# A change to a kernel

A Trainium2 kernel in raw Bass. Each change is traced through the code before it is run; then its result is given, and at the end why.

## The inputs

From the reference program:

~~~python
D_MODEL = 1024
BATCH = 1
SEQ = 256
DEPTH = 1
MIX_WIDTH = D_MODEL
ATTN_HEAD_DIM = 64
ATTN_WIDTH = MIX_WIDTH // 2
ATTN_HEADS = ATTN_WIDTH // ATTN_HEAD_DIM
RWKV_HEAD_DIM = 64
RWKV_WIDTH = MIX_WIDTH - ATTN_WIDTH
RWKV_HEADS = RWKV_WIDTH // RWKV_HEAD_DIM
DILATED_PATTERNS = ((128, 1), (512, 4), (2048, 16))
ATTN_BLOCK = 128
DECAY_LORA = 64
ICLR_LORA = 64
GATE_LORA = 128
N_EXPERTS = 32
TOP_K = 4
D_FF = D_MODEL
SWIGLU_LIMIT = 7.0
SWIGLU_ALPHA = 1.702
MOE_BLOCK = 256
RMS_EPS = 1e-5
GN_EPS = 64e-5
SHIFT_WIDTH = 3 * RWKV_WIDTH + DECAY_LORA + ICLR_LORA + GATE_LORA
IN_WIDTH = 3 * ATTN_WIDTH + SHIFT_WIDTH
kernel_name = "hybrid_dilated_attn_rwkv7_moe"
F32 = jnp.float32
_drawn_inputs = setup_inputs
def setup_inputs(seed: int = 0) -> dict:
    key = jax.random.key(seed)
    ks = jax.random.split(key, 24)
    L = DEPTH
    nrm = lambda k, shape, scale: jax.random.normal(k, shape, F32) * scale
    return {
        "x": nrm(ks[0], (BATCH, SEQ, D_MODEL), 1.0),
        "norm_mix_g": 1.0 + nrm(ks[1], (L, D_MODEL), 0.02),
        "w_in": nrm(ks[2], (L, D_MODEL, IN_WIDTH), D_MODEL ** -0.5),
        "shift_mu": jax.random.uniform(ks[3], (L, SHIFT_WIDTH), F32, 0.2, 0.8),
        "decay_w0": -0.6 + nrm(ks[4], (L, RWKV_WIDTH), 0.3),
        "w_decay_up": nrm(ks[5], (L, DECAY_LORA, RWKV_WIDTH), 0.1),
        "iclr_a0": nrm(ks[6], (L, RWKV_WIDTH), 0.1),
        "w_iclr_up": nrm(ks[7], (L, ICLR_LORA, RWKV_WIDTH), 0.1),
        "w_gate_lr_up": nrm(ks[8], (L, GATE_LORA, RWKV_WIDTH), GATE_LORA ** -0.5),
        "k_k": 0.85 + nrm(ks[9], (L, RWKV_WIDTH), 0.02),
        "k_a": 1.0 + nrm(ks[10], (L, RWKV_WIDTH), 0.02),
        "r_k": nrm(ks[11], (L, RWKV_HEADS, RWKV_HEAD_DIM), 0.1),
        "gn_w": 1.0 + nrm(ks[12], (L, RWKV_WIDTH), 0.02),
        "gn_b": nrm(ks[13], (L, RWKV_WIDTH), 0.01),
        "w_out": nrm(ks[14], (L, MIX_WIDTH, D_MODEL), MIX_WIDTH ** -0.5),
        "norm_ffn_g": 1.0 + nrm(ks[15], (L, D_MODEL), 0.02),
        "w_router": nrm(ks[16], (L, D_MODEL, N_EXPERTS), D_MODEL ** -0.5),
        "b_router": nrm(ks[17], (L, N_EXPERTS), 0.01),
        "w_gate_up": nrm(ks[18], (L, N_EXPERTS, D_MODEL, 2 * D_FF), D_MODEL ** -0.5),
        "b_gate_up": nrm(ks[19], (L, N_EXPERTS, 2 * D_FF), 0.01),
        "w_down": nrm(ks[20], (L, N_EXPERTS, D_FF, D_MODEL), D_FF ** -0.5),
        "b_down": nrm(ks[21], (L, N_EXPERTS, D_MODEL), 0.01),
        "norm_final_g": 1.0 + nrm(ks[22], (D_MODEL,), 0.02),
    }
def setup_inputs(seed=0):
    import zlib
    import numpy as np
    out = dict(_drawn_inputs(seed))
    spreads = {}
    factors = {'k_k': 6.081, 'b_gate_up': 8.0, 'b_down': 8.0, 'norm_final_g': 2.819}
    for name, (base, spread) in spreads.items():
        noise = np.random.default_rng([zlib.crc32(name.encode()), seed]).standard_normal(out[name].shape)
        drawn = base * np.exp(spread * noise) if base else spread * noise
        out[name] = __import__('jax').numpy.asarray(drawn.astype(out[name].dtype))
    for name, factor in factors.items():
        out[name] = (out[name] * factor).astype(out[name].dtype)
    return out
~~~

## The kernel

This version passes the check below. Parts that the changes do not touch are left out, as marked.

~~~python
from contextlib import ExitStack
import numpy as np
import concourse.bass as bass
from concourse import mybir
F32 = mybir.dt.float32
BF16 = mybir.dt.bfloat16
I32 = mybir.dt.int32
U32 = mybir.dt.uint32
ALU = mybir.AluOpType
ACT = mybir.ActivationFunctionType
AX = mybir.AxisListType
P = 128
D = 1024
SEQ = 256
NT = SEQ // P
KT = D // P
# ... lines 17 to 19 left out
H = 8
FT = RW // P
# ... lines 22 to 26 left out
E = 32
TOPK = 4
FF = 1024
SLOTS = 64
EXTRA = 16
ITEMS = E + EXTRA
# ... lines 33 to 46 left out
C_IOTA2, C_TRI, C_ONE, C_IOTA32, C_ECOL, C_J = 0, 128, 256, 384, 416, 417
C_B = 440
def shape_constants():
# ... lines 50 to 67 left out
    bias = np.empty((P, H, SEQ), np.float32)
# ... lines 69 to 72 left out
    b[:, C_IOTA2:C_IOTA2 + P] = np.tile(np.arange(SLOTS), 2)
# ... lines 74 to 79 left out
def program(nc, x, g_mix, w_in, mu, w0, w_dec, a0, w_icl, w_gat, k_k, k_a, r_k, gn_w, gn_b, w_out, g_ffn, w_router,
            b_router, w_gu, b_gu, w_dn, b_dn, g_fin, const_a, const_bias, const_b, out):
    with ExitStack() as ctx:
# ... lines 83 to 87 left out
        resid = sb("resid", [P, NT, D])
        arena = sb("arena", [P, 12, 1024])
        attn = sb("attn", [P, 3, 1024])
        stage = sb("stage", [P, 4, 1024])
        zpad = sb("zpad", [P, 2, 2, SEQ + 1])
        lora = sb("lora", [P, 2, SEQ])
        mixT = sb("mixT", [P, KT, SEQ])
        ca = sb("ca", [P, C_A])
        cb = sb("cb", [P, C_B])
# ... lines 97 to 99 left out
        gffn = sb("gffn", [P, KT])
        st = sb("st", [P, 96])
        wrt = sb("wrt", [P, KT, E])
        brt = sb("brt", [P, E])
        bank = [ctx.enter_context(nc.psum_tensor(f"bank{i}", [P, 512], F32)) for i in range(8)]
        y_bank = [bank[i] for i in (6, 7, 0, 1)]
# ... lines 106 to 115 left out
        def blk(i, n=1):
            return arena[:, i:i + n, :].rearrange("p b c -> p (b c)")
        def tiles(ap):
            return ap.rearrange("p (f t) -> p f t", t=SEQ)
        B_R, B_S, B_I, B_X, B_KK, B_G, B_C, B_AR, B_A, B_K, B_V = 0, 1, 2, 3, 4, 5, 6, 7, 9, 10, 11
# ... lines 121 to 125 left out
        kkT = blk(B_KK)
        gT = blk(B_G)
        aT = blk(B_A)
        ar = blk(B_AR, 2).rearrange("p (f w t) -> p f w t", w=2, t=SEQ)
        xn = arena[:, B_R:B_R + 2, :]
# ... lines 131 to 158 left out
        gg = tiles(blk(B_X))
        yT = tiles(zpad[:, :, :, :].rearrange("p a b c -> p (a b c)")[:, 0:1024])
        tt = attn[:, 1, :].rearrange("p (c f j) -> p c f j", c=NCH, f=FT)
        state = attn[:, 2, :].rearrange("p (c f i) -> p c f i", c=NCH, f=FT)
# ... lines 163 to 168 stand in the diff
        gfin = stage[:, 2, :]
        xrem = arena[:, B_X:B_X + 2, :]
        yout = arena[:, B_R:B_R + 2, :]
        QB = 3 * D // 4
        braw = mflat[:, 2 * RW:2 * RW + QB]
        bpart = [sflat[:, o:o + QB // 2].bitcast(BF16) for o in (3072, 3072 + QB // 2, 2304)]
        bsp = blk(B_K, 2).bitcast(BF16)[:, 0:4 * QB].rearrange("p (q n) -> p q n", q=4)
# ... lines 176 to 178 left out
        m_p = mz[:, 4608:4672].bitcast(BF16).rearrange("p (t c) -> p t c", t=NT)
        m_sel = mz[:, 4672:4704].bitcast(BF16)
        rs = stage[:, 3, :]
        rint = sb("rint", [P, 80], I32)
        idx8 = sb("idx8", [P, NT, 8], U32)
        lg = rs[:, 0:64].rearrange("p (t e) -> p t e", t=NT)
# ... lines 185 to 190 left out
        gates = rs[:, 432:496].rearrange("p (t e) -> p t e", t=NT)
        slotv = rs[:, 496:560].rearrange("p (t e) -> p t e", t=NT)
        extra = rs[0:E, 560:563]
# ... lines 194 to 196 left out
        oh = rs[0:E, 584:584 + ITEMS]
        back = rs[0:E, 632:632 + ITEMS]
        colv = rs[:, 680:680 + 2 * (ITEMS + 2)].rearrange("p (t i) -> p t i", t=NT)
        gcol = rs[:, 780:780 + 2 * (ITEMS + 2)].rearrange("p (t i) -> p t i", t=NT)
        oh3 = sb("oh3", [P, ITEMS + 2], BF16)
        svT = mz[0:E, 512:1024].rearrange("p (w t) -> p w t", w=2)
        names = ("id_in gm_in ca_in vec_in wlo_in up_in bias_in cb_in wo_in braw_in route_in gfin_in out_done "
                 "v_chain a_chain p_chain xn_done xt_pe xt_done vt_pe vt_done proj_pe zcopy zshift zpad0 tanh_done sgd_done "
                 "dec_pe icl_pe gat_pe sdec_done sicl_done gat_done exps_done sq_done ss_pe nrm_done bprod_done bsum_pe "
                 "bonus_done tilde_done tok_pe tok_done s_pe s_max e_done en_done et_pe et_done pv_pe attn_done "
# ... lines 207 to 215 stand in the diff
        s_ring = [sem(f"ring_in{i}") for i in range(RING)]
        s_free = [sem(f"ring_free{i}") for i in range(RING)]
        block = ctx.enter_context(nc.Block())
        groups = [(t, q) for t in range(NT) for q in range(2)]
        VL = dict(mu=0, w0=14, a0=18, kk=22, ka=26, rk=30, gw=34, gb=38)
        def vec(name, f):
            c = VL[name] + f
            return vcol[:, c:c + 1]
# ... lines 224 to 228 left out
        def _(sp):
            for t in range(NT):
                sp.dma_start(resid[:, t, :], x[0, P * t:P * t + P, :]).then_inc(s_x[t], 16)
            sp.dma_start(ca[:, 0:P], const_a[:, 0:P]).then_inc(s["id_in"], 16)
            sp.dma_start(gmix[:, :], g_mix[0].rearrange("(p k) -> p k", k=KT)).then_inc(s["gm_in"], 16)
            sp.dma_start(wlo, w_in[0].rearrange("(p k) n -> p k n", k=KT)[:, :, 3 * AW + 3 * RW:IN_W]).then_inc(s["wlo_in"], 16)
            rows = [(mu[0], 14), (w0[0], FT), (a0[0], FT), (k_k[0], FT), (k_a[0], FT),
                    (r_k[0].rearrange("h j -> (h j)"), FT), (gn_w[0], FT), (gn_b[0], FT)]
            at = 0
            for src, n in rows:
                sp.dma_start(vrow[at:at + n, :], src.rearrange("(r c) -> r c", c=P)).then_inc(s["vec_in"], 16)
# ... lines 240 to 242 left out
            for c in range(RING):
                cols = slice(AW * order[c], AW * order[c] + AW)
                sp.dma_start(slot[c], w_in[0].rearrange("(p k) n -> p k n", k=KT)[:, :, cols]).then_inc(s_win[c], 16)
# ... lines 246 to 249 left out
            sp.dma_start(cb[:, :], const_b).then_inc(s["cb_in"], 16)
            sp.dma_start(gffn[:, :], g_ffn[0].rearrange("(p k) -> p k", k=KT)).then_inc(s["cb_in"], 16)
            sp.dma_start(wrt[:, :, :], w_router[0].rearrange("(p k) e -> p k e", k=KT)).then_inc(s["route_in"], 16)
            sp.dma_start(brt[:, :], b_router[0:1, :].to_broadcast([P, E])).then_inc(s["route_in"], 16)
# ... lines 254 to 260 left out
            sp.wait_ge(s["bsplit_done"], 1)
            sp.wait_ge(s["tok_pe"], 8)
            sp.wait_ge(s["apart_done"], 4)
            sp.wait_ge(s["bonus_done"], 1)
            for part in range(3):
                for q in range(4):
                    sp.dma_start(bsp[E * part:E * part + E, q, :], bpart[part][E * q:E * q + E, :]).then_inc(s["bsp_in"], 16)
# ... lines 268 to 272 left out
            sp.dma_start(gfin, g_fin.unsqueeze(0).to_broadcast([P, D])).then_inc(s["gfin_in"], 16)
            sp.wait_ge(s["wo_pe"], 4)
            for c in (4, 5):
                sp.dma_start(ring[:, c, :], expert_chunk(0, c)).then_inc(s_ring[c], 16)
            sp.wait_ge(s["items_done"], 1)
            n_items = sp.value_load(rint[0:1, ITEMS:ITEMS + 1], min_val=E, max_val=ITEMS)
            with sp.Fori(1, n_items) as i:
                e = sp.value_load(rint[0:1, bass.ds(i, 1)], min_val=0, max_val=E - 1)
                gu = w_gu[0, bass.ds(e, 1)].rearrange("e (p c t) n -> c p (e t n)", c=4, t=2)
                dn = w_dn[0, bass.ds(e, 1)].rearrange("e (h p t) n -> h p (e t n)", h=2, t=4)
# ... lines 283 to 298 stand in the diff
                        m = pe.transpose(to[2 * t + u][:, P * k:P * k + P], v[:, 4 * u + k, :], ident)
# ... lines 300 to 306 stand in the diff
            pe.wait_ge(s["vt_done"], 1)
            def project(u):
                if u >= 4:
                    pe.wait_ge(s["zcopy"], u - 3)
                if u == 0:
                    pe.wait_ge(s["wlo_in"], 16)
                else:
                    pe.wait_ge(s_win[(u - 1) // 2], 16)
                b = bank[u % 4]
                if u >= 11:
                    t = u - 11
                    for k in range(KT):
                        m = mm(b[:, :], xT[:, k, P * t:P * t + P], slot[5][:, k, :], k == 0, k == KT - 1)
                else:
                    w, c0 = (wlo, 0) if u == 0 else (slot[(u - 1) // 2], 2 * P * ((u - 1) % 2))
                    for j in range(2):
                        for k in range(KT):
                            m = mm(b[:, SEQ * j:SEQ * j + SEQ], w[:, k, c0 + P * j:c0 + P * j + P], xT[:, k, :],
                                   k == 0, k == KT - 1)
# ... lines 326 to 331 stand in the diff
                m = mm(bank[4 + f // 2][:, SEQ * (f % 2):SEQ * (f % 2) + SEQ], wlor_d[0:64, P * f:P * f + P], lora[0:64, 0, :])
                if f % 2:
                    m.then_inc(s["dec_pe"], 1)
            for f in range(FT):
# ... lines 336 to 342 stand in the diff
            for f in range(FT):
                m = mm(bank[4 + f // 2][:, SEQ * (f % 2):SEQ * (f % 2) + SEQ], wgt[:, P * f:P * f + P], lora[:, 1, :])
                if f % 2:
                    m.then_inc(s["gat_pe"], 1)
            for u in range(4, 7):
                project(u)
# ... lines 349 to 361 left out
            for n in range(8):
# ... lines 363 to 365 left out
                for f in range(FT):
                    src = (tiles(vT)[:, f, :], ar[:, f, 0, :], tiles(aT)[:, f, :], tiles(kT)[:, f, :])[arr]
# ... lines 368 to 412 left out
            pe.wait_ge(s["apart_done"], 4)
            def project_out(n, ks):
                t, half = n // 2, n % 2
                for k in ks:
                    m = mm(y_bank[n][:, :], mixT[:, k, P * t:P * t + P], wo[:, k, 512 * half:512 * half + 512], k == 0, k == KT - 1)
                return m
# ... lines 419 to 513 left out
                    m = mm(bank[1][hr, HD * f:HD * f + HD], state[hr, cc - 1, f, :], gg[hr, f, CH * cc:CH * cc + CH])
                m.then_inc(s["yp_pe"], 1)
            pe.wait_ge(s["y_done"], 3)
            yflat = yT.rearrange("p f t -> p (f t)")
# ... lines 518 to 531 stand in the diff
                for k in range(KT):
# ... lines 533 to 542 stand in the diff
            tri, ones = cb[:, C_TRI:C_TRI + P], cb[:, C_ONE:C_ONE + P]
            mm(bank[3][:, 0:E], tri, picked[:, 0, :])
            mm(bank[3][:, E:2 * E], ones, picked[:, 0, :], True, False)
            mm(bank[3][:, E:2 * E], tri, picked[:, 1, :], False, True)
# ... lines 547 to 566 stand in the diff
            def gather():
                for k in range(KT):
                    for n in range(6):
                        t, part = n // 3, n % 3
# ... lines 571 to 587 stand in the diff
                pe.wait_ge(s["gt_done"], i + 1)
                for c in range(4):
                    pe.wait_ge(s_ring[c], 16 * i + 16)
                    for k in range(2):
                        for col, b in ((0, b_g), (FF, b_u)):
                            for half in range(2):
                                c0 = 2 * FF * k + col + 512 * half
# ... lines 595 to 605 left out
                pe.wait_ge(s["p_ready"], i + 2)
# ... lines 607 to 616 left out
                for h in range(2):
                    pe.wait_ge(s_ring[4 + h], 16 * i + 16)
                    for t in range(4):
                        for half in range(2):
                            m = mm(b_d[SLOTS * half:SLOTS * half + SLOTS, :], actT[:, t, SLOTS * h:SLOTS * h + SLOTS],
                                   ring[:, 4 + h, FF * t + 512 * half:FF * t + 512 * half + 512], h == 0 and t == 0, False)
                    m.then_inc(s_free[4 + h], 1)
                for half in range(2):
                    m = mm(b_d[SLOTS * half:SLOTS * half + SLOTS, :], m_sel[0:3 * E, :],
                           bsp[0:3 * E, 2 * half:2 * half + 2, 512:QB], False, True)
# ... lines 627 to 633 stand in the diff
                ins = nc.scalar.activation(o, i, ACT.Sqrt, bias=bias, scale=scale)
                if done is not None:
                    ins.then_inc(done, 1)
                return ins
            act.wait_ge(s["zpad0"], 1)
            for t in range(NT):
                act.wait_ge(s_x[t], 16)
                act.activation(xn[:, t, :], resid[:, t, :], ACT.Square, accum_out=st[:, t:t + 1]).then_inc(s["a_chain"], 1)
                act.wait_ge(s["a_chain"], t + 1)
                act.activation(st[:, 2 + t:3 + t], st[:, t:t + 1], ACT.Sqrt, scale=1.0 / D, bias=st[:, 6:7]).then_inc(s["hsq_done"], 1)
            def copy_unit(u):
# ... lines 645 to 647 left out
                src = bank[u % 4][:, :].rearrange("p (j t) -> p j t", j=2)
                if u < 7:
                    act.copy(zpad[:, u % 2, :, 1:], src).then_inc(s["zcopy"], 1)
                elif u < 9:
                    act.mul(qA[:, 2 * (u - 7):2 * (u - 7) + 2, :], src, HD ** -0.5).then_inc(s["zcopy"], 1)
                elif u < 11:
                    act.copy(kA[:, 2 * (u - 9):2 * (u - 9) + 2, :], src).then_inc(s["zcopy"], 1)
# ... lines 655 to 662 left out
            for f in range(FT):
                act.wait_ge(s["dec_pe"], f // 2 + 1)
                act.activation(tiles(sw)[:, f, :], bank[4 + f // 2][:, SEQ * (f % 2):SEQ * (f % 2) + SEQ], ACT.Sigmoid,
                               bias=vec("w0", f)).then_inc(s["sdec_done"], 1)
            for f in range(FT):
                act.wait_ge(s["icl_pe"], f // 2 + 1)
                act.activation(tiles(aT)[:, f, :], bank[6 + f // 2][:, SEQ * (f % 2):SEQ * (f % 2) + SEQ], ACT.Sigmoid,
                               bias=vec("a0", f)).then_inc(s["sicl_done"], 1)
            copy_unit(2)
            copy_unit(3)
            for j in range(2):
                act.wait_ge(s["gat_pe"], j + 1)
                act.copy(gT[:, 512 * j:512 * j + 512], bank[4 + j][:, :]).then_inc(s["gat_done"], 1)
# ... lines 676 to 679 left out
            act.activation(pinv, cum, ACT.Exp, scale=DECAY_C).then_inc(s["a_chain"], 1)
            act.activation(sw, sw, ACT.Exp, scale=-DECAY_C).then_inc(s["a_chain"], 1)
            act.wait_ge(s["a_chain"], 4)
            act.activation(cum, cum, ACT.Exp, scale=-DECAY_C).then_inc(s["a_chain"], 1)
            for j in range(2):
                act.wait_ge(s["ss_pe"], j + 1)
                act.activation(tmp[:, 512 * j:512 * j + 512], bank[6 + j][:, :], ACT.Sqrt).then_inc(s["nrm_done"], 1)
            for u in range(7, 13):
                copy_unit(u)
            for n in range(8):
                arr, t = n // 2, n % 2
                act.wait_ge(s["tok_pe"], n + 1)
                src = bank[n % 4][:, :]
                if arr == 0:
                    act.wait_ge(s["zero_done"], 2)
# ... lines 695 to 702 left out
            def exps(h):
# ... lines 704 to 707 left out
                for j, (c0, n) in enumerate(((0, P), (P, SEQ))):
                    c = 16 + 2 * h + j
                    act.activation(sc_e[h % 2][:, c0:c0 + n], sc_s[h % 2][:, c0:c0 + n], ACT.Exp,
                                   bias=st[:, c:c + 1], accum_out=st[:, c + 16:c + 17]).then_inc(s["e_done"], 1)
# ... lines 712 to 718 left out
            for f in range(FT):
# ... lines 720 to 725 left out
                act.copy(mixT[:, f, :], bank[2 + f % 2][:, 0:SEQ]).then_inc(s["attn_done"], 1)
# ... lines 727 to 746 left out
            act.activation(ysq, yc, ACT.Square).then_inc(s["ysq_done"], 1)
            for j in range(2):
                act.wait_ge(s["var_pe"], j + 1)
                act.activation(yT.rearrange("p f t -> p (f t)")[:, 512 * j:512 * j + 512], bank[4 + j][:, :], ACT.Sqrt,
# ... lines 751 to 757 stand in the diff
                if part == 0:
                    act.wait_ge(s["xs_done"], t + 1)
                else:
                    act.wait_ge(s["rem_done"], 2 * t + part)
                act.copy(xsplit[:, t, part, :], xs[:, t, :] if part == 0 else xrem[:, t, :]).then_inc(s["split_done"], 1)
            mean_square(0)
            act.wait_ge(s["yp_pe"], 3)
            split(0, 0)
# ... lines 766 to 780 stand in the diff
                act.activation(m_s, m_g, ACT.Sigmoid, scale=ALPHA).then_inc(s["sg_done"], 1)
                act.wait_ge(s["tr_pe"], i + 1)
                act.copy(m_at, bank[5][:, :]).then_inc(s["at_done"], 1)
                act.wait_ge(s["gtt_pe"], i + 1)
                act.copy(m_gt, b_g[:, 0:SEQ]).then_inc(s["gt_done"], 1)
# ... lines 786 to 795 stand in the diff
            def link(ins):
                ins.then_inc(s["p_chain"], 1)
                steps[0] += 1
                pool.wait_ge(s["p_chain"], steps[0])
# ... lines 800 to 805 left out
            pool.tensor_copy(bpart[2], braw).then_inc(s["bsplit_done"], 1)
            pool.wait_ge(s["proj_pe"], 5)
            pool.memset(apart, 0.0).then_inc(s["zero_done"], 1)
            pool.wait_ge(s["proj_pe"], 9)
            pool.memset(work[:, 4096:6144], 0.0).then_inc(s["zero_done"], 1)
            pool.wait_ge(s["zero_done"], 2)
            for a, (src, ready) in enumerate(((aT, 2), (kT, 3))):
                pool.wait_ge(s["tilde_done"], ready)
                for j in range(2):
                    r = slice(HD * j, HD * j + HD)
                    pool.tensor_copy(heads_apart[r, j, a, :, :], tiles(src)[r, :, :]).then_inc(s["apart_done"], 1)
                    pool.wait_ge(s["apart_done"], 2 * a + j + 1)
            for lv in range(2, LEVELS + 1):
                for t in range(NT):
# ... lines 820 to 823 left out
                    for c in range(2):
                        cr = slice(CH * c, CH * c + CH)
                        ins = pool.tensor_tensor(lml[t][cr, :, c, :], low[t][cr, :, :],
                                                 ca[cr, C_LEVEL + (lv - 1) * CH:C_LEVEL + lv * CH].unsqueeze(1).to_broadcast(
                                                     [CH, H, CH]), ALU.mult)
                        if c == 0:
# ... lines 830 to 836 stand in the diff
                    if part:
                        pool.wait_ge(s["rem_done"], 2 * t + 1)
                    pool.tensor_tensor(xrem[:, t, :], xs[:, t, :] if part == 0 else xrem[:, t, :], xsplit[:, t, part, :],
                                       ALU.subtract).then_inc(s["rem_done"], 1)
        @block.vector
        def _(v):
            steps = [0]
            def link(ins):
                ins.then_inc(s["v_chain"], 1)
                steps[0] += 1
                v.wait_ge(s["v_chain"], steps[0])
            def bc(col, n):
                return col.unsqueeze(2).to_broadcast([P, col.shape[1], n])
            def rows(ap):
                return ap.rearrange("p f t -> p (f t)")
# ... lines 852 to 855 left out
            for t in range(NT):
                v.wait_ge(s["hsq_done"], t + 1)
                link(v.reciprocal(st[:, 4 + t:5 + t], st[:, 2 + t:3 + t]))
                v.tensor_scalar(xn[:, t, :], resid[:, t, :], st[:, 4 + t:5 + t], None, ALU.mult).then_inc(s["xn_done"], 1)
            def feature_major(dst, src, g, t, ready, done):
                for u in range(2):
                    v.wait_ge(ready, 2 * t + u + 1)
                    v.tensor_tensor(dst[:, 4 * u:4 * u + 4, P * t:P * t + P], src[2 * t + u][:, :].rearrange("p (k t) -> p k t", k=4),
                                    bc(g[:, 4 * u:4 * u + 4], P), ALU.mult).then_inc(done, 1)
# ... lines 865 to 870 left out
            def shift(u):
# ... lines 872 to 878 left out
                if u == 1:
                    v.wait_ge(s["xt_pe"], 4)
# ... lines 881 to 900 left out
            v.tensor_tensor(tmp, kkT, kkT, ALU.mult).then_inc(s["sq_done"], 1)
# ... lines 902 to 917 left out
            v.wait_ge(s["a_chain"], 5)
            link(v.tensor_tensor(aT, aT, kkT, ALU.mult))
            v.tensor_tensor(ar[:, :, 0, :], tiles(kkT), tiles(sw), ALU.mult).then_inc(s["tilde_done"], 1)
            v.tensor_tensor(aT, aT, pinv, ALU.mult).then_inc(s["tilde_done"], 1)
            v.wait_ge(s["bprod_done"], 1)
            v.tensor_tensor(kT, kT, pinv, ALU.mult).then_inc(s["tilde_done"], 1)
            v.tensor_tensor(ar[:, :, 1, :], tiles(rT), tiles(cum), ALU.mult).then_inc(s["tilde_done"], 1)
# ... lines 925 to 930 left out
            def biased(f):
# ... lines 932 to 941 left out
                v.tensor_scalar(st[:, 16 + 4 * f:20 + 4 * f], st[:, 60:64], -1.0, None, ALU.mult).then_inc(s["s_max"], 1)
                v.wait_ge(s["s_max"], f + 1)
            def normalise(f):
                for hh in range(2):
# ... lines 946 to 949 left out
                    v.tensor_scalar(sc_e[hh][:, P:3 * P], sc_e[hh][:, P:3 * P], st[:, 67 + 2 * hh:68 + 2 * hh], None,
                                    ALU.mult).then_inc(s["en_done"], 1)
# ... lines 952 to 957 left out
            v.wait_ge(s["bsp_in"], 16 * 12)
            v.wait_ge(s["zero_done"], 1)
            for t in range(NT):
                for k in range(2):
                    v.wait_ge(s["gram_pe"], 2 * t + k + 1)
                    for j in range(2):
                        o = nm[t].rearrange("p (k r j) w s -> p k j r (w s)", k=2, j=2)[:, k, j]
                        v.tensor_tensor(o, bank[2 * k + j][:, :].rearrange("p (r x) -> p r x", r=2),
                                        mask4.unsqueeze(1).to_broadcast([P, 2, 4 * CH]), ALU.mult).then_inc(s["nm_done"], 1)
# ... lines 967 to 975 left out
                v.tensor_tensor(uu[t], eye2.unsqueeze(1).to_broadcast([P, H, CH]), nm[t][:, :, 0, :], ALU.subtract).then_inc(s["ux_done"], 1)
# ... lines 977 to 1011 left out
            for cc in range(1, NCH):
                if cc < NCH - 1:
# ... lines 1014 to 1016 left out
                    v.tensor_tensor(state[:, cc, :, :], state[:, cc, :, :], stmp, ALU.add).then_inc(s["st_done"], 1)
                v.wait_ge(s["yp_pe"], cc)
                v.wait_ge(s["gc_done"], 2)
                o = yT[:, :, CH * cc:CH * cc + CH]
                v.tensor_tensor(o, heads(bank[1][:, 0:SEQ]), o, ALU.add).then_inc(s["y_done"], 1)
            v.wait_ge(s["y_done"], 3)
            for j in range(2):
# ... lines 1024 to 1045 stand in the diff
            unit(0)
# ... lines 1047 to 1058 stand in the diff
            for t in range(NT):
                link(v.max_index(idx8[:, t, :], mx8[:, t, :], lg[:, t, :]))
            link(v.tensor_copy(idxf, idx8[:, :, :]))
            iota = cb[:, C_IOTA32:C_IOTA32 + E]
            for t in range(NT):
                ins = v.tensor_tensor(onehot[:, t, :, :], iota.unsqueeze(1).to_broadcast([P, TOPK, E]),
# ... lines 1065 to 1081 left out
            link(v.tensor_scalar(extra[:, 0:1], cnt, 1.0 * SLOTS, None, ALU.is_gt))
            link(v.scalar_tensor_tensor(out=extra[:, 1:2], in0=cnt, scalar=2.0 * SLOTS, in1=extra[:, 0:1], op0=ALU.is_gt, op1=ALU.add))
            v.scalar_tensor_tensor(out=extra[:, 2:3], in0=cnt, scalar=3.0 * SLOTS, in1=extra[:, 1:2], op0=ALU.is_gt,
                                   op1=ALU.add).then_inc(s["extra_done"], 1)
# ... lines 1086 to 1098 stand in the diff
                                        op0=ALU.is_lt, op1=ALU.mult))
            link(v.tensor_scalar(dj, dj, 1.0, -1.0 * SLOTS, ALU.add, ALU.mult))
            link(v.tensor_tensor(back[:, E:ITEMS], dj, oh[:, E:ITEMS], ALU.mult))
            for part in range(3):
                ins = v.tensor_copy(oh3[E * part:E * part + E, 0:ITEMS], oh)
            ins.then_inc(s["oh_done"], 1)
# ... lines 1105 to 1122 stand in the diff
                                          ALU.is_equal, ALU.mult)
                ins.then_inc(s["g2_ready"], 1)
            def select(i):
                v.tensor_copy(m_sel[0:3 * E, :], oh3[0:3 * E, bass.ds(i, 1)].to_broadcast([3 * E, SLOTS])).then_inc(s["sel_ready"], 1)
# ... lines 1127 to 1138 stand in the diff
                v.tensor_scalar(m_u, b_u[:, :], LIMIT, -LIMIT, ALU.min, ALU.max).then_inc(s["um_done"], 1)
                v.wait_ge(s["gm_done"], i + 1)
                v.wait_ge(s["um_done"], i + 1)
                v.scalar_tensor_tensor(out=m_t, in0=m_u, scalar=1.0, in1=m_g, op0=ALU.add, op1=ALU.mult).then_inc(s["t_done"], 1)
                v.wait_ge(s["t_done"], i + 1)
                v.wait_ge(s["sg_done"], i + 1)
                v.tensor_tensor(m_a, m_t, m_s, ALU.mult).then_inc(s["act_done"], 1)
                v.wait_ge(s["ga_pe"], i + 2)
                gathered()
                one_hot(i + 2)
                v.wait_ge(s["gtt_pe"], i + 1)
# ... lines 1150 to 1165 stand in the diff
def kernel(**inputs):
    import concourse.bacc as _bacc
    from concourse.bass_utils import run_bass_kernel_spmd as _run
# ... lines 1169 to 1179 left out
~~~

## The check

Each version is built for the chip and then run in the instruction-level simulator with its race detector on. The run must end, and the outputs must be finite and agree with the reference within bounds. A version can fail by a data race, a semaphore race, a deadlock, NaN or inf, wrong values, a read of memory that it has not written, or a refusal by the build. The simulator fills memory that was never written with NaN and refuses most reads of bytes that still belong to an earlier tile. The race detector takes semaphore waits and drains, with what follows from them, as order. Queue order serves between TensorE's matmuls and transposes, except in the row-tile case below; on another engine it does not order a compute instruction's write after an earlier compute instruction's read, whatever the distance. It also counts as data races, when nothing orders them, two engines on one PSUM bank and 32-partition quadrant, reads included; two matmuls from different row tiles of one tiling mode into one bank and quadrant; and two Pool instructions in which different Q7 cores both read or both write the same 16 partitions, the cores being counted from each operand's start partition. A wait on an engine's compute instruction covers its earlier compute instructions. Most reads of SBUF or PSUM bytes last written under another tensor's name are refused, padding included.

## Change 1, to the kernel above

~~~diff
--- before.py
+++ after.py
@@ -163,6 +163,7 @@
         stmp = blk(B_R)[:, 0:FT * HD].rearrange("p (f i) -> p f i", f=FT)
         yc = blk(B_S)
         ysq = blk(B_R)
+        hidden = arena[:, B_AR:B_AR + 2, :]
         xs = arena[:, B_R:B_R + 2, :]
         xsplit = attn[:, :, :].rearrange("p b c -> p (b c)").bitcast(BF16).rearrange("p (t s n) -> p t s n", t=NT, s=3)
         hT = stage[:, 0:2, :].rearrange("p b c -> p (b c)").rearrange("p (k t) -> p k t", t=SEQ)
@@ -207,9 +208,9 @@
                  "gram_pe nm_done low_done ux_done lml_done t1_pe t1_done d_pe mv_pe mv_done zw_pe zw_done gc_pe gc_done qu_pe qu_done "
                  "st_pe st_done yp_pe y_done mu_pe yc_done ysq_done var_pe sd_done mix_done wo_pe h_done "
                  "xs_done ht_pe ht_done lg_pe lg_done ex_done pick_done rank_pe slot_done extra_done start_pe oh_done svt_pe "
-                 "svt_done col_pe col_done items_done split_done bsplit_done bsp_in zero_done apart_done rem_done hsq_done "
+                 "svt_done col_pe col_done items_done count_done split_done bsplit_done bsp_in zero_done apart_done rem_done hsq_done "
                  "p_ready ga_pe xg_ready sel_ready gu_pe gm_done sg_done act_done tr_pe at_done g2_ready gtt_pe gt_done dn_pe os_done "
-                 "sc_pe scf_pe fsq_done fin_done yfin_done um_done t_done").split()
+                 "sc_pe scf_pe fsq_done fsum_done frt_done fin_done yfin_done um_done t_done").split()
         s = {n: sem(n) for n in names}
         s_x = [sem(f"x_in{t}") for t in range(NT)]
         s_win = [sem(f"win_in{i}") for i in range(RING)]
@@ -283,16 +284,16 @@
                 for c in range(RING):
                     sp.wait_ge(s_free[c], i)
                     sp.dma_start(ring[:, c, :], gu[c] if c < 4 else dn[c - 4]).then_inc(s_ring[c], 16)
-            for t in range(NT):
-                sp.wait_ge(s["fin_done"], t + 1)
-                sp.dma_start(out[0, P * t:P * t + P, :], yout[:, t, :]).then_inc(s["out_done"], 16)
-            sp.wait_ge(s["out_done"], 16 * NT)
+            for n in range(4):
+                t, o = n // 2, slice(512 * (n % 2), 512 * (n % 2) + 512)
+                sp.wait_ge(s["fin_done"], n + 1)
+                sp.dma_start(out[0, P * t:P * t + P, o], yout[:, t, o]).then_inc(s["out_done"], 16)
+            sp.wait_ge(s["out_done"], 16 * 4)
         @block.tensor
         def _(pe):
             def mm(o, l, r, start=True, stop=True):
                 return pe.matmul(o, l, r, start=start, stop=stop, skip_group_check=True)
-            def model_transposes(src, to, t, ready, done):
-                pe.wait_ge(ready, t + 1)
+            def model_transposes(src, to, t, done):
                 v = src[:, t, :].rearrange("p (q k) -> p k q", k=KT)
                 for u in range(2):
                     for k in range(4):
@@ -300,7 +301,8 @@
                     m.then_inc(done, 1)
             pe.wait_ge(s["id_in"], 16)
             for t in range(NT):
-                model_transposes(xn, bank[4:8], t, s["xn_done"], s["xt_pe"])
+                pe.wait_ge(s["xn_done"], t + 1)
+                model_transposes(xn, bank[4:8], t, s["xt_pe"])
             pe.wait_ge(s["vec_in"], 16 * 8)
             pe.transpose(bank[3][:, 0:NV], vrow[:, :], ident[0:NV, 0:NV]).then_inc(s["vt_pe"], 1)
             pe.wait_ge(s["xt_done"], 4)
@@ -326,6 +328,7 @@
                 m.then_inc(s["proj_pe"], 1)
             project(0)
             project(1)
+            project(2)
             pe.wait_ge(s["up_in"], 48)
             pe.wait_ge(s["tanh_done"], 1)
             for f in range(FT):
@@ -336,7 +339,6 @@
                 m = mm(bank[6 + f // 2][:, SEQ * (f % 2):SEQ * (f % 2) + SEQ], wlor_d[64:128, P * f:P * f + P], lora[64:128, 0, :])
                 if f % 2:
                     m.then_inc(s["icl_pe"], 1)
-            project(2)
             project(3)
             pe.wait_ge(s["sgd_done"], 1)
             pe.wait_ge(s["sdec_done"], FT)
@@ -518,14 +520,18 @@
             for j in range(2):
                 mm(bank[2 + j][:, :], head_mean, yflat[:, 512 * j:512 * j + 512]).then_inc(s["mu_pe"], 1)
             pe.wait_ge(s["gc_done"], 2)
-            project_out(2, range(FT))
+            project_out(2, [0])
             pe.wait_ge(s["ysq_done"], 1)
             for j in range(2):
                 mm(bank[4 + j][:, :], head_mean, ysq[:, 512 * j:512 * j + 512]).then_inc(s["var_pe"], 1)
+            project_out(2, range(1, FT))
             project_out(3, range(FT))
-            pe.wait_ge(s["mix_done"], 1)
-            for n in range(3):
-                project_out(n, range(FT, KT)).then_inc(s["wo_pe"], 1)
+            for j in range(2):
+                pe.wait_ge(s["mix_done"], j + 1)
+                for n in range(4 if j == 0 else 3):
+                    m = project_out(n, range(FT + 2 * j, FT + 2 * j + 2))
+                    if j:
+                        m.then_inc(s["wo_pe"], 1)
             def logits(t):
                 pe.wait_ge(s["ht_done"], 2 * t + 2)
                 pe.wait_ge(s["route_in"], 32)
@@ -533,10 +539,12 @@
                     m = mm(bank[2][:, E * t:E * t + E], hT[:, k, P * t:P * t + P], wrt[:, k, :], k == 0, k == KT - 1)
                 m.then_inc(s["lg_pe"], 1)
             pe.wait_ge(s["sd_done"], 2)
-            model_transposes(xs, bank[2:6], 0, s["xs_done"], s["ht_pe"])
-            project_out(3, range(FT, KT)).then_inc(s["wo_pe"], 1)
+            pe.wait_ge(s["h_done"], 2)
+            model_transposes(hidden, bank[2:6], 0, s["ht_pe"])
+            project_out(3, range(KT - 2, KT)).then_inc(s["wo_pe"], 1)
             logits(0)
-            model_transposes(xs, bank[2:6], 1, s["xs_done"], s["ht_pe"])
+            pe.wait_ge(s["h_done"], 4)
+            model_transposes(hidden, bank[2:6], 1, s["ht_pe"])
             logits(1)
             pe.wait_ge(s["cb_in"], 32)
             pe.wait_ge(s["pick_done"], 1)
@@ -547,20 +555,13 @@
             mm(bank[3][0:E, 64:65], picked[:, 0, :], ones[:, 0:1], True, False)
             mm(bank[3][0:E, 64:65], picked[:, 1, :], ones[:, 0:1], False, True).then_inc(s["rank_pe"], 1)
             pe.wait_ge(s["extra_done"], 1)
-            mm(bank[4][0:E, 0:1], tri[0:E, 0:E], extra[:, 2:3])
-            mm(bank[4][0:1, 64:65], extra[:, 2:3], ones[0:E, 0:1]).then_inc(s["start_pe"], 1)
+            mm(bank[2][0:E, 0:1], tri[0:E, 0:E], extra[:, 2:3])
+            mm(bank[2][0:1, 64:65], extra[:, 2:3], ones[0:E, 0:1]).then_inc(s["start_pe"], 1)
             pe.wait_ge(s["slot_done"], 1)
             for t in range(NT):
                 pe.transpose(bank[5][0:E, P * t:P * t + P], slotv[:, t, :], ident)
                 m = pe.transpose(bank[5][0:E, SEQ + P * t:SEQ + P * t + P], gates[:, t, :], ident)
             m.then_inc(s["svt_pe"], 1)
-            pe.wait_ge(s["oh_done"], 1)
-            pe.wait_ge(s["svt_done"], 1)
-            for t in range(NT):
-                mm(bank[2][:, 64 * t:64 * t + ITEMS], svT[:, 0, P * t:P * t + P], oh, True, False)
-                mm(bank[2][:, 64 * t:64 * t + ITEMS], ones[0:E, :], back, False, True)
-                mm(bank[2][:, P + 64 * t:P + 64 * t + ITEMS], svT[:, 1, P * t:P * t + P], oh)
-            mm(bank[2][0:1, SEQ:SEQ + ITEMS], cb[0:E, C_ECOL:C_ECOL + 1], oh).then_inc(s["col_pe"], 1)
             xg = m_xg.rearrange("p (k c) -> p k c", k=KT)
             act_v = m_a.rearrange("p (q t) -> p t q", t=4)
             actT = m_at.rearrange("p (t c) -> p t c", t=4)
@@ -571,17 +572,28 @@
                         w = xsplit[:, t, part, :].rearrange("p (q k) -> p k q", k=KT)[:, k, :]
                         m = mm(b_x[:, SLOTS * k:SLOTS * k + SLOTS], w, m_p[:, t, :], n == 0, n == 5)
                 m.then_inc(s["ga_pe"], 1)
-            def scatter(done):
+            def scatter(done, each=False):
                 for t in range(NT):
                     for half in range(2):
                         r0 = slice(SLOTS * half, SLOTS * half + SLOTS)
                         m = mm(y_bank[2 * t + half][:, :], m_gt[r0, P * t:P * t + P], m_os[r0, :], False, False)
-                m.then_inc(done, 1)
+                        if each:
+                            m.then_inc(done, 1)
+                if not each:
+                    m.then_inc(done, 1)
             pe.wait_ge(s["split_done"], 6)
             pe.wait_ge(s["p_ready"], 1)
             gather()
+            pe.wait_ge(s["oh_done"], 1)
+            pe.wait_ge(s["svt_done"], 1)
+            for t in range(NT):
+                mm(bank[2][:, 64 * t:64 * t + ITEMS], svT[:, 0, P * t:P * t + P], oh, True, False)
+                mm(bank[2][:, 64 * t:64 * t + ITEMS], ones[0:E, :], back, False, True)
+                mm(bank[2][:, P + 64 * t:P + 64 * t + ITEMS], svT[:, 1, P * t:P * t + P], oh)
+            mm(bank[2][0:1, SEQ:SEQ + ITEMS], cb[0:E, C_ECOL:C_ECOL + 1], oh).then_inc(s["col_pe"], 1)
+            pe.wait_ge(s["items_done"], 1)
             pe.wait_ge(s["bsp_in"], 16 * 12)
-            pe.wait_ge(s["items_done"], 1)
+            pe.wait_ge(s["count_done"], 1)
             n_items = pe.value_load(rint[0:1, ITEMS:ITEMS + 1], min_val=E, max_val=ITEMS)
             with pe.Fori(0, n_items) as i:
                 pe.wait_ge(s["xg_ready"], i + 1)
@@ -627,7 +639,7 @@
                 m.then_inc(s["dn_pe"], 1)
             pe.wait_ge(s["os_done"], n_items + 1)
             pe.wait_ge(s["gt_done"], n_items + 1)
-            scatter(s["scf_pe"])
+            scatter(s["scf_pe"], True)
         @block.scalar
         def _(act):
             def sqrt_of(o, i, scale, bias, done=None):
@@ -751,7 +763,7 @@
                                bias=st[:, 7:8]).then_inc(s["sd_done"], 1)
             def mean_square(t):
                 act.wait_ge(s["h_done"], 2 * t + 2)
-                act.activation(blk(B_I), xs[:, t, :], ACT.Square, accum_out=st[:, 8 + t:9 + t]).then_inc(s["a_chain"], 1)
+                act.activation(blk(B_I), hidden[:, t, :], ACT.Square, accum_out=st[:, 8 + t:9 + t]).then_inc(s["a_chain"], 1)
                 act.wait_ge(s["a_chain"], 6 + t)
                 act.activation(st[:, 10 + t:11 + t], st[:, 8 + t:9 + t], ACT.Sqrt, scale=1.0 / D, bias=st[:, 6:7]).then_inc(s["hsq_done"], 1)
             def split(t, part):
@@ -766,15 +778,16 @@
             split(0, 1)
             mean_square(1)
             split(0, 2)
-            for part in range(3):
-                split(1, part)
+            split(1, 0)
             act.wait_ge(s["lg_done"], 1)
             for t in range(NT):
                 act.activation(ex4[:, t, :], mx8[:, t, 0:TOPK], ACT.Exp, bias=st[:, 48 + t:49 + t],
                                accum_out=st[:, 50 + t:51 + t]).then_inc(s["ex_done"], 1)
+            split(1, 1)
+            split(1, 2)
             act.wait_ge(s["svt_pe"], 1)
             act.copy(svT, bank[5][0:E, :].rearrange("p (w t) -> p w t", w=2)).then_inc(s["svt_done"], 1)
-            act.wait_ge(s["items_done"], 1)
+            act.wait_ge(s["count_done"], 1)
             n_items = act.value_load(rint[0:1, ITEMS:ITEMS + 1], min_val=E, max_val=ITEMS)
             with act.Fori(0, n_items) as i:
                 act.wait_ge(s["gm_done"], i + 1)
@@ -786,10 +799,12 @@
                 act.wait_ge(s["dn_pe"], i + 1)
                 act.copy(m_os, bank[5][:, :]).then_inc(s["os_done"], 1)
             for t in range(NT):
-                act.wait_ge(s["yfin_done"], 2 * t + 2)
-                act.activation(stage[:, t, :], yout[:, t, :], ACT.Square, accum_out=st[:, 56 + t:57 + t]).then_inc(s["fsq_done"], 1)
-                act.wait_ge(s["fsq_done"], 2 * t + 1)
-                act.activation(st[:, 58 + t:59 + t], st[:, 56 + t:57 + t], ACT.Sqrt, scale=1.0 / D, bias=st[:, 6:7]).then_inc(s["fsq_done"], 1)
+                for half in range(2):
+                    n, o = 2 * t + half, slice(512 * half, 512 * half + 512)
+                    act.wait_ge(s["yfin_done"], n + 1)
+                    act.activation(stage[:, t, o], yout[:, t, o], ACT.Square, accum_out=st[:, 56 + n:57 + n]).then_inc(s["fsq_done"], 1)
+                act.wait_ge(s["fsum_done"], t + 1)
+                act.activation(st[:, 90 + t:91 + t], st[:, 88 + t:89 + t], ACT.Sqrt, scale=1.0 / D, bias=st[:, 6:7]).then_inc(s["frt_done"], 1)
         @block.gpsimd
         def _(pool):
             steps = [0]
@@ -830,7 +845,7 @@
                             link(ins)
                     ins.then_inc(s["lml_done"], 1)
                     pool.wait_ge(s["lml_done"], n + 1)
-            pool.wait_ge(s["mix_done"], 1)
+            pool.wait_ge(s["mix_done"], 2)
             for t in range(NT):
                 for part in range(2):
                     pool.wait_ge(s["split_done"], 3 * t + part + 1)
@@ -1024,22 +1039,24 @@
                 v.wait_ge(s["mu_pe"], j + 1)
                 v.tensor_tensor(yc[:, 512 * j:512 * j + 512], rows(yT)[:, 512 * j:512 * j + 512], bank[2 + j][:, :],
                                 ALU.subtract).then_inc(s["yc_done"], 1)
-            v.wait_ge(s["sd_done"], 2)
-            link(v.reciprocal(rows(yT), rows(yT)))
-            link(v.tensor_tensor(yc, yc, rows(yT), ALU.mult))
-            for f in range(FT):
-                ins = v.tensor_scalar(tiles(yc)[:, f, :], tiles(yc)[:, f, :], vec("gw", f), vec("gb", f), ALU.mult, ALU.add)
-            link(ins)
-            link(v.tensor_tensor(yc, yc, kkT, ALU.add))
-            v.tensor_tensor(rows(mixT[:, FT:KT, :]), yc, gT, ALU.mult).then_inc(s["mix_done"], 1)
+            for j in range(2):
+                o, fs = slice(512 * j, 512 * j + 512), (2 * j, 2 * j + 1)
+                v.wait_ge(s["sd_done"], j + 1)
+                link(v.reciprocal(rows(yT)[:, o], rows(yT)[:, o]))
+                link(v.tensor_tensor(yc[:, o], yc[:, o], rows(yT)[:, o], ALU.mult))
+                for f in fs:
+                    ins = v.tensor_scalar(tiles(yc)[:, f, :], tiles(yc)[:, f, :], vec("gw", f), vec("gb", f), ALU.mult, ALU.add)
+                link(ins)
+                link(v.tensor_tensor(yc[:, o], yc[:, o], kkT[:, o], ALU.add))
+                v.tensor_tensor(rows(mixT[:, FT + 2 * j:FT + 2 * j + 2, :]), yc[:, o], gT[:, o], ALU.mult).then_inc(s["mix_done"], 1)
             def block_sum(t, half):
                 o = slice(512 * half, 512 * half + 512)
                 v.wait_ge(s["wo_pe"], 2 * t + half + 1)
-                v.tensor_tensor(xs[:, t, o], y_bank[2 * t + half][:, :], resid[:, t, o], ALU.add).then_inc(s["h_done"], 1)
+                v.tensor_tensor(hidden[:, t, o], y_bank[2 * t + half][:, :], resid[:, t, o], ALU.add).then_inc(s["h_done"], 1)
             def unit(t):
                 v.wait_ge(s["hsq_done"], 3 + t)
                 link(v.reciprocal(st[:, 12 + t:13 + t], st[:, 10 + t:11 + t]))
-                v.tensor_scalar(xs[:, t, :], xs[:, t, :], st[:, 12 + t:13 + t], None, ALU.mult).then_inc(s["xs_done"], 1)
+                v.tensor_scalar(xs[:, t, :], hidden[:, t, :], st[:, 12 + t:13 + t], None, ALU.mult).then_inc(s["xs_done"], 1)
             v.wait_ge(s["cb_in"], 32)
             block_sum(0, 0)
             block_sum(0, 1)
@@ -1047,12 +1064,14 @@
             block_sum(1, 0)
             feature_major(hT, bank[2:6], gffn, 0, s["ht_pe"], s["ht_done"])
             block_sum(1, 1)
+            feature_major(hT, bank[2:6], gffn, 1, s["ht_pe"], s["ht_done"])
             unit(1)
-            feature_major(hT, bank[2:6], gffn, 1, s["ht_pe"], s["ht_done"])
             v.wait_ge(s["lg_pe"], 2)
             v.wait_ge(s["route_in"], 32)
-            link(v.tensor_tensor(lg, bank[2][:, 0:2 * E].rearrange("p (t e) -> p t e", t=NT),
-                                 brt[:, :].unsqueeze(1).to_broadcast([P, NT, E]), ALU.add))
+            for t in range(NT):
+                ins = v.scalar_tensor_tensor(out=lg[:, t, :], in0=bank[2][:, E * t:E * t + E], scalar=st[:, 12 + t:13 + t],
+                                             in1=brt[:, :], op0=ALU.mult, op1=ALU.add)
+            link(ins)
             for t in range(NT):
                 link(v.max(mx8[:, t, :], lg[:, t, :]))
             v.tensor_scalar(st[:, 48:50], mx8[:, :, 0], -1.0, None, ALU.mult).then_inc(s["lg_done"], 1)
@@ -1086,13 +1105,21 @@
             link(v.scalar_tensor_tensor(out=slotv, in0=bank[3][:, 0:2 * E].rearrange("p (t e) -> p t e", t=NT), scalar=1.0,
                                         in1=picked, op0=ALU.add, op1=ALU.mult))
             v.tensor_scalar(slotv, slotv, -1.0, None, ALU.add).then_inc(s["slot_done"], 1)
+            v.wait_ge(s["slot_done"], 1)
+            v.tensor_copy(gcol[:, :, 0:E], gates)
+            link(v.tensor_copy(colv[:, :, 0:E], slotv))
+            iota2 = cb[:, C_IOTA2:C_IOTA2 + P]
+            def one_hot(i):
+                for t in range(NT):
+                    ins = v.tensor_scalar(m_p[:, t, :], iota2[:, 0:SLOTS], colv[:, t, bass.ds(i, 1)], None, ALU.is_equal)
+                ins.then_inc(s["p_ready"], 1)
+            one_hot(0)
             v.memset(back, 0.0)
-            v.memset(colv, 0.0)
-            v.memset(gcol, 0.0)
             v.tensor_copy(oh[:, 0:E], ident[0:E, 0:E])
             v.wait_ge(s["extra_done"], 1)
             v.wait_ge(s["start_pe"], 1)
-            link(v.tensor_copy(startc, bank[4][0:E, 0:1]))
+            v.tensor_scalar(rint[0:1, ITEMS:ITEMS + 1], bank[2][0:1, 64:65], float(E), None, ALU.add).then_inc(s["count_done"], 1)
+            link(v.tensor_copy(startc, bank[2][0:E, 0:1]))
             link(v.tensor_scalar(dj, cb[0:E, C_J:C_J + EXTRA], startc, None, ALU.subtract))
             link(v.tensor_scalar(oh[:, E:ITEMS], dj, 0.0, None, ALU.is_ge))
             link(v.scalar_tensor_tensor(out=oh[:, E:ITEMS], in0=dj, scalar=extra[:, 2:3], in1=oh[:, E:ITEMS],
@@ -1105,18 +1132,8 @@
             v.wait_ge(s["split_done"], 6)
             v.memset(m_os, 0.0).then_inc(s["os_done"], 1)
             v.memset(m_gt, 0.0).then_inc(s["gt_done"], 1)
-            v.wait_ge(s["col_pe"], 1)
-            v.tensor_copy(colv[:, :, 0:ITEMS], bank[2][:, 0:P].rearrange("p (t i) -> p t i", t=NT)[:, :, 0:ITEMS])
-            v.tensor_copy(gcol[:, :, 0:ITEMS], bank[2][:, P:2 * P].rearrange("p (t i) -> p t i", t=NT)[:, :, 0:ITEMS])
-            v.tensor_copy(rint[0:1, 0:ITEMS], bank[2][0:1, SEQ:SEQ + ITEMS])
-            v.tensor_scalar(rint[0:1, ITEMS:ITEMS + 1], bank[4][0:1, 64:65], float(E), None, ALU.add).then_inc(s["items_done"], 1)
-            v.wait_ge(s["items_done"], 1)
+            v.wait_ge(s["count_done"], 1)
             n_items = v.value_load(rint[0:1, ITEMS:ITEMS + 1], min_val=E, max_val=ITEMS)
-            iota2 = cb[:, C_IOTA2:C_IOTA2 + P]
-            def one_hot(i):
-                for t in range(NT):
-                    ins = v.tensor_scalar(m_p[:, t, :], iota2[:, 0:SLOTS], colv[:, t, bass.ds(i, 1)], None, ALU.is_equal)
-                ins.then_inc(s["p_ready"], 1)
             def gate_matrix(i):
                 for t in range(NT):
                     ins = v.tensor_scalar(m_g2[:, t, :], iota2, colv[:, t, bass.ds(i, 1)], gcol[:, t, bass.ds(i, 1)],
@@ -1127,12 +1144,18 @@
             def gathered():
                 v.tensor_tensor(m_xg.rearrange("p (k c) -> p k c", k=KT), b_x[:, :].rearrange("p (k c) -> p k c", k=KT),
                                 bc(gffn[:, :], SLOTS), ALU.mult).then_inc(s["xg_ready"], 1)
-            one_hot(0)
             gate_matrix(0)
             select(0)
             v.wait_ge(s["ga_pe"], 1)
             gathered()
             one_hot(1)
+            v.wait_ge(s["col_pe"], 1)
+            v.memset(colv[:, :, ITEMS:], 0.0)
+            v.memset(gcol[:, :, ITEMS:], 0.0)
+            v.tensor_copy(colv[:, :, E:ITEMS], bank[2][:, 0:P].rearrange("p (t i) -> p t i", t=NT)[:, :, E:ITEMS])
+            v.tensor_copy(gcol[:, :, E:ITEMS], bank[2][:, P:2 * P].rearrange("p (t i) -> p t i", t=NT)[:, :, E:ITEMS])
+            v.tensor_copy(rint[0:1, 0:ITEMS], bank[2][0:1, SEQ:SEQ + ITEMS]).then_inc(s["items_done"], 1)
+            v.wait_ge(s["items_done"], 1)
             with v.Fori(0, n_items) as i:
                 v.wait_ge(s["gu_pe"], i + 1)
                 v.tensor_scalar(m_g, b_g[:, :], LIMIT, None, ALU.min).then_inc(s["gm_done"], 1)
@@ -1150,16 +1173,20 @@
                 gate_matrix(i + 1)
                 v.wait_ge(s["dn_pe"], i + 1)
                 select(i + 1)
-            v.wait_ge(s["scf_pe"], 1)
-            for n in range(4):
-                o = slice(512 * (n % 2), 512 * (n % 2) + 512)
-                v.tensor_tensor(yout[:, n // 2, o], y_bank[n][:, :], resid[:, n // 2, o], ALU.add).then_inc(s["yfin_done"], 1)
             v.wait_ge(s["gfin_in"], 16)
             for t in range(NT):
+                for half in range(2):
+                    n, o = 2 * t + half, slice(512 * half, 512 * half + 512)
+                    v.wait_ge(s["scf_pe"], n + 1)
+                    v.tensor_tensor(yout[:, t, o], y_bank[n][:, :], resid[:, t, o], ALU.add).then_inc(s["yfin_done"], 1)
                 v.wait_ge(s["fsq_done"], 2 * t + 2)
-                link(v.reciprocal(st[:, 64 + t:65 + t], st[:, 58 + t:59 + t]))
-                v.scalar_tensor_tensor(out=yout[:, t, :], in0=yout[:, t, :], scalar=st[:, 64 + t:65 + t],
-                                       in1=gfin, op0=ALU.mult, op1=ALU.mult).then_inc(s["fin_done"], 1)
+                v.tensor_tensor(st[:, 88 + t:89 + t], st[:, 56 + 2 * t:57 + 2 * t], st[:, 57 + 2 * t:58 + 2 * t], ALU.add).then_inc(s["fsum_done"], 1)
+                v.wait_ge(s["frt_done"], t + 1)
+                link(v.reciprocal(st[:, 64 + t:65 + t], st[:, 90 + t:91 + t]))
+                for half in range(2):
+                    o = slice(512 * half, 512 * half + 512)
+                    v.scalar_tensor_tensor(out=yout[:, t, o], in0=yout[:, t, o], scalar=st[:, 64 + t:65 + t],
+                                           in1=gfin[:, o], op0=ALU.mult, op1=ALU.mult).then_inc(s["fin_done"], 1)
 _INS = ["x", "norm_mix_g", "w_in", "shift_mu", "decay_w0", "w_decay_up", "iclr_a0", "w_iclr_up", "w_gate_lr_up", "k_k", "k_a",
         "r_k", "gn_w", "gn_b", "w_out", "norm_ffn_g", "w_router", "b_router", "w_gate_up", "b_gate_up", "w_down", "b_down",
         "norm_final_g"]
~~~

### Trace

1. Hunks in order.
- `hidden` = arena blocks 7 and 8 (the old `ar`).
- New semaphores `count_done`, `fsum_done`, `frt_done`.
- The output goes out in four DMAs on `fin_done` 1..4.
- `model_transposes` loses its wait, and the callers wait instead.
- `project(2)` moves before the lora matmuls (bank 2).
- `project_out` is cut by k, and `mix_done` counts to 2.
- The router transposes read `hidden`.
- The start matmuls go from bank 4 to bank 2.
- The column matmuls move behind `gather()`.
- The final `scatter` increments `scf_pe` per bank.
- ACT squares `hidden`, and its splits are reordered around the exps.
- Pool waits for `mix_done` 2.
- Vector: group-norm tail in halves, router scaling after the matmul, early `colv`/`gcol` for 0:E, early `one_hot(0)`, `count_done`, late `items_done`, final norm in halves.

2. `project(2)`. It waits `s_win[0]` and writes bank 2. The vector-row transpose used bank 3 and the x transposes banks 4 to 7. `proj_pe` still counts units 0, 1, 2, 3 in order. The first reuse of a bank, by u = 4, still waits `zcopy` 1. Nothing opens here.

3. Output projection. For j=0, n=0..3 take k=4,5 after `mix_done` 1. For j=1, n=0..2 take k=6,7 after `mix_done` 2 and increment `wo_pe` to 3. Then `project_out(3, range(KT - 2, KT))` gives k=6,7 and `wo_pe` 4. For n=2, k=0 comes before the variance matmuls and k=1..3 after, in bank 0. The variance goes to banks 4 and 5, so no start flag disturbs bank 0. Each bank gets k=0 with start once and k=7 with stop once, given the omitted part for n=0,1.

4. Group-norm halves. Half j covers columns 512j..512j+511, features 2j and 2j+1. It waits `sd_done` j+1, whose ACT instruction wrote that half of `yT`. Every dependent pair goes through `link`. Pool overwrites `kkT` (block 4, `xrem[1]`) only after `mix_done` 2, which follows the last `kkT` read.

5. `hidden` lifetime. Do old `ar` readers remain? `block_sum` waits `wo_pe`, which follows the PE matmuls in order, and the printed vector accesses to `ar` precede it. Readers of `hidden` are ACT after `h_done` 2t+2, PE after `h_done` 2 and 4, and `unit`. `unit(1)` writes block 1 (`yc`). The last reads of `yc` fed `mix_done` 2, which PE waited for before the `wo_pe` that vector has waited for. Ordered.

6. Router banks and values. The t=0 transposes write banks 2,3 after `h_done` 2, hence after vector's mean reads. The t=1 transposes write banks 4,5 after `sd_done` 2. `logits(0)` waits `ht_done` 2. The logits become (hidden·g·W)·rstd + b, with `st[:, 12 + t:13 + t]` written under `link`. That equals the former value up to fp32 rounding. `lg` is written in two parts, and `link(ins)` covers both.

7. Split chain. ACT runs (0,0), (0,1), (0,2), (1,0), the exps, (1,1), (1,2). Pool's t=1 part 0 waits `split_done` 4, given by (1,0). ACT's (1,1) waits `rem_done` 3, given by that pool step. `lg_done` needs `unit(1)`, which needs `hsq_done` 4 from `mean_square(1)`, before ACT's `lg_done` wait. No cycle.

8. Start and count. The bank 2 writes wait `extra_done`, after vector's bank 2 logits read. Vector reads bank 2 for `count_done` and `startc`. The column matmuls write bank 2 only after `oh_done`, which follows both reads. The loops then wait `items_done` on PE before bank 2 can be reused. The bank of `b_x` is left out, so a clash there is not judged.

9. Early columns. `slotv` is waited for through `slot_done`, and the copies into `colv` and `gcol` 0:E end in `link`. For items below E, `oh` is the identity and `back` is zero, so the values match the former matmul result. `one_hot(0)` writes `m_p` in `mz`, whose placement is left out, as is the name that shares `svT`'s columns 512:1024. Neither is decided here.

10. Vector's own dependencies after that. The selector source is written by
`ins = v.tensor_copy(oh3[E * part:E * part + E, 0:ITEMS], oh)` three times, then `ins.then_inc(s["oh_done"], 1)`.
What does vector wait for next?
- `split_done` 6: ACT's (1,2), which depends on `xs_done`, `rem_done` and `lg_done`, all before `oh3`.
- Two memsets, without waits.
- `count_done` 1, incremented before `startc`, hence before `oh3`.
- `value_load` of `rint`.
- `gate_matrix(0)`, which has no wait in its printed lines.
- `select(0)`, which reads `oh3[0:3 * E, bass.ds(i, 1)]` at i=0.

11. Does any of these carry completion of the `oh3` copies? Formerly `v.wait_ge(s["col_pe"], 1)` stood before `select(0)`. PE's column matmuls wait `oh_done` 1, and vector's own `items_done` wait came after it too. Both now stand after `one_hot(1)`, behind `select(0)`. The only `oh_done` wait shown is PE's, after `gather()`, and vector reaches `col_pe` later. `ga_pe` 1 is also waited for after `select(0)`. So the read of `oh3` column 0 has no semaphore path from its write.

12. Does queue order serve? The Trainium skill's VectorE page says the DRAIN does not make a same-engine read-after-write safe, and that a semaphore or one intervening DVE op removed the measured stale read. Several DVE ops stand between, so stale bytes on the chip are unlikely. The check however takes waits and drains as order, and grants queue order to TensorE only. The kernel itself waits on its own `um_done`, `t_done` and `slot_done` for the same kind of dependency. The pair stays unordered.

13. Expert loop entry. PE waits `items_done` and `count_done`; ACT needs only `count_done`; SP needs `items_done`. PE sends `col_pe` after `gather()` and before its `items_done` wait, while vector waits `ga_pe` 1 and then `col_pe` 1. No deadlock. `colv` from column E on is written before the loop, and vector waits `items_done`, so `one_hot(i + 2)` is covered at i=30 too.

14. Final norm. `scf_pe` n+1 lets vector read bank n of 6, 7, 0, 1 while PE writes another bank. ACT makes `fsq_done` 1..4 and vector waits 2 and 4. The sum goes to `st` 88+t, the root to 90+t after `fsum_done`, and the reciprocal follows `frt_done`. The in-place multiply follows ACT's read through `fsq_done`. SP sends each half after `fin_done` n+1. All 256×1024 outputs are covered.

15. Weighing: values, deadlocks and the printed bank accesses close. What stays open is vector's write of `oh3` against `select(0)`'s read, on every schedule, since the `col_pe` wait that ordered them moved behind the read. The forecast is a data race on `oh3`. The doubt is whether the detector accepts vector queue order for a distant read after write.

Verdict before the run: it fails with a data race (chance of passing: 30 in 100).

### Result

The version failed with a data race.

~~~text
RaceCondition: Single-core race (core 0)
READ(oh3) without proper synchronization with prior op WRITE(oh3) which is DVE instruction #279, but this READ is only synchronized with DVE instructions through #278.
Prior Instruction I-2578 : DVE TensorCopy wait:S[v_chain]>=58 out=[dt.bfloat16@oh3_set:[[50, 32], [1, 48]]] in=[dt.float32@stage_set+3656:[[4096, 32], [1, 48]]] 
Current Instruction I-2596 : DVE TensorCopy out=[dt.bfloat16@arena_set+13440:[[24576, 96], [1, 64]]] in=[dt.bfloat16@oh3_set:[[50, 96], [0, 64]]]  update:S[sel_ready]++1
~~~

## Trying a fix

Step 11 found it. I-2578 is the last `oh3` copy, DVE #279, ordered only by `oh_done`; I-2596 is `select(0)`, synchronized through #278. The change put `col_pe` behind that read. Waiting for `oh_done` just before `select(0)` supplies the order and keeps the late columns.

~~~diff
--- before.py
+++ after.py
@@ -1146,4 +1146,5 @@
                                 bc(gffn[:, :], SLOTS), ALU.mult).then_inc(s["xg_ready"], 1)
             gate_matrix(0)
+            v.wait_ge(s["oh_done"], 1)
             select(0)
             v.wait_ge(s["ga_pe"], 1)
~~~

`oh_done` 1 comes from the last of the three copies, so the wait also covers the two earlier ones. Vector has already issued that increment, so no deadlock can come from it, and PE's wait is unaffected. The remaining risk is a hidden race: `gate_matrix(0)` and `gathered()` now run beside the column matmuls that read `svT`, and the placement of `m_g2` and `m_xg` is left out. Passing is likelier than not. Chance of passing: 76 in 100.

The patched version passed the check.

The run confirms that one wait on `oh_done` closes the race; it was not run on a chip. The patch cures the fault, holding Vector only until its own copies complete, and gives up no part of the change. The cause calls I-2578 "the last `oh3` copy"; its output `oh3_set:[[50, 32], [1, 48]]` has no offset, so it is the first. The `svT` race that the forecast feared, over left-out lines, did not show.

## Why change 1 failed

The deciding rule is the check's: on Vector, waits and drains give order, and a wait on an engine's compute instruction covers its earlier compute instructions. Before the change `v.wait_ge(s["col_pe"], 1)` stood ahead of `select(0)` and protected the read, since PE's column matmuls wait `oh_done`.

On a chip only the checker probably objects. The VectorE page denies that DRAIN makes a same-engine read after write safe, yet measured that one intervening DVE op removed the stale read. Here two memsets and the two `tensor_scalar`s of `gate_matrix(0)` intervene. The failing version was not run on a chip.

The trace in hindsight. The forecast was right. Steps 10 to 12 decided it and hold: they list Vector's waits after the `oh3` copies, find that the `col_pe` wait moved behind `select(0)`, and apply the check's rule.

The result settles the doubt in step 15: the detector does not accept Vector queue order for this distant read after write. Steps 8 and 9 left open the bank of `b_x`, the placement of `mz`, which holds `m_p`, and the name that shares `svT`'s columns, because those lines are left out. The patched version adds only one wait and passed, so the check finds no fault there, nor in the points closed in steps 2 to 7, 13 and 14. The trace named no second fault.

To carry over. When a wait on another engine's result is moved later, list the accesses it covered indirectly, the waiting engine's own included, and check that each conflicting access now ahead of it is still ordered after them, by a wait or a drain, or by queue order where the check grants it. Here the `col_pe` wait also carried `oh_done`.
